# A change to a kernel

A Trainium2 kernel in raw Bass. Each change is traced through the code before it is run; then its result is given, and at the end why.

## The inputs

From the reference program:

~~~python
D_MODEL = 1024
BATCH = 1
SEQ = 512
DEPTH = 1
DEC_BATCH = 8
DEC_SEQ = 8
PAST_LEN = 4096
PAGE_SIZE = 128
MIX_WIDTH = D_MODEL
SGU_WIDTH = MIX_WIDTH // 2
CONV_WIDTH = MIX_WIDTH - SGU_WIDTH
SGU_HEADS = 4
SGU_HEAD_DIM = SGU_WIDTH // SGU_HEADS
CHUNK = 128
CONV_K = 31
MEM_TOKENS = 256
X_HEADS = 4
X_HEAD_DIM = D_MODEL // X_HEADS
FFN_DIM = 4 * D_MODEL
IN_COLS = 2 * SGU_WIDTH + 2 * CONV_WIDTH
EPS = 1e-6
kernel_name = 'hymba_sgu_conformer_macaron_decoder_step'
_drawn_inputs = setup_inputs
def setup_inputs(seed: int = 0) -> dict:
    key = jax.random.key(seed)
    ks = iter(jax.random.split(key, 48))
    def nrm(shape, scale):
        return jax.random.normal(next(ks), shape, jnp.float32) * scale
    def gain(shape):
        return 1.0 + nrm(shape, 0.02)
    L = DEPTH
    d = D_MODEL
    return {
        'x_prompt': nrm((BATCH, SEQ, d), 1.0),
        'x_sample': nrm((DEC_BATCH, DEC_SEQ, d), 1.0),
        'mem_prompt': nrm((BATCH, MEM_TOKENS, d), 1.0),
        'cache_mem_k': nrm((L, DEC_BATCH, MEM_TOKENS, X_HEADS, X_HEAD_DIM), 1.0),
        'cache_mem_v': nrm((L, DEC_BATCH, MEM_TOKENS, X_HEADS, X_HEAD_DIM), 1.0),
        'state_conv': nrm((L, DEC_BATCH, CONV_K - 1, CONV_WIDTH), 0.5),
        'ffn1_g_pre': gain((L, d)),
        'ffn1_w_gate': nrm((L, d, FFN_DIM), d ** -0.5),
        'ffn1_w_up': nrm((L, d, FFN_DIM), d ** -0.5),
        'ffn1_w_down': nrm((L, FFN_DIM, d), FFN_DIM ** -0.5),
        'ffn1_g_post': gain((L, d)),
        'mix_g_pre': gain((L, d)),
        'mix_w_in': nrm((L, d, IN_COLS), d ** -0.5),
        'sgu_ln_g': gain((L, SGU_WIDTH)),
        'sgu_ln_b': nrm((L, SGU_WIDTH), 0.02),
        'sgu_w_s': nrm((L, SGU_HEADS, CHUNK, CHUNK), CHUNK ** -0.5),
        'sgu_b_s': 1.0 + nrm((L, SGU_HEADS, CHUNK), 0.02),
        'conv_w': nrm((L, CONV_K, CONV_WIDTH), CONV_K ** -0.5),
        'conv_b': nrm((L, CONV_WIDTH), 0.02),
        'conv_ln_g': gain((L, CONV_WIDTH)),
        'conv_ln_b': nrm((L, CONV_WIDTH), 0.02),
        'mix_w_out': nrm((L, MIX_WIDTH, d), MIX_WIDTH ** -0.5),
        'mix_g_post': gain((L, d)),
        'mem_g': gain((L, d)),
        'xattn_g_pre': gain((L, d)),
        'xattn_w_q': nrm((L, d, X_HEADS * X_HEAD_DIM), d ** -0.5),
        'xattn_w_k': nrm((L, d, X_HEADS * X_HEAD_DIM), d ** -0.5),
        'xattn_w_v': nrm((L, d, X_HEADS * X_HEAD_DIM), d ** -0.5),
        'xattn_w_o': nrm((L, X_HEADS * X_HEAD_DIM, d), (X_HEADS * X_HEAD_DIM) ** -0.5),
        'xattn_g_post': gain((L, d)),
        'ffn2_g_pre': gain((L, d)),
        'ffn2_w_gate': nrm((L, d, FFN_DIM), d ** -0.5),
        'ffn2_w_up': nrm((L, d, FFN_DIM), d ** -0.5),
        'ffn2_w_down': nrm((L, FFN_DIM, d), FFN_DIM ** -0.5),
        'ffn2_g_post': gain((L, d)),
    }
def setup_inputs(seed=0):
    import zlib
    import numpy as np
    out = dict(_drawn_inputs(seed))
    spreads = {}
    factors = {'ffn1_g_pre': 3.885,
     'ffn1_g_post': 5.909,
     'sgu_ln_g': 8.091,
     'sgu_ln_b': 8.57,
     'sgu_b_s': 4.702,
     'conv_b': 4.197,
     'conv_ln_g': 7.084,
     'conv_ln_b': 8.0,
     'mix_g_post': 4.064,
     'mem_g': 2.911,
     'xattn_g_pre': 4.992,
     'xattn_g_post': 18.973,
     'ffn2_g_pre': 28.985,
     'ffn2_g_post': 47.087}
    for name, (base, spread) in spreads.items():
        noise = np.random.default_rng([zlib.crc32(name.encode()), seed]).standard_normal(out[name].shape)
        drawn = base * np.exp(spread * noise) if base else spread * noise
        out[name] = __import__('jax').numpy.asarray(drawn.astype(out[name].dtype))
    for name, factor in factors.items():
        out[name] = (out[name] * factor).astype(out[name].dtype)
    return out
~~~

## The kernel

This version passes the check below. Parts that the changes do not touch are left out, as marked.

~~~python
from contextlib import ExitStack
import concourse.bass as bass
from concourse import mybir
F32 = mybir.dt.float32
F32R = mybir.dt.float32r
ACT = mybir.ActivationFunctionType
ALU = mybir.AluOpType
AX_X = mybir.AxisListType.X
ds = bass.ds
PARTS = 2
PDT = F32R
PRODUCTS = [(0, 0), (0, 1), (1, 0)]
P = 128
D = 1024
KT = D // P
FFN = 4096
# ... lines 17 to 19 left out
T = SEQ + NB * DEC
HALF = T // 2
FOLD = T // 4
SPANS = FFN // 512
# ... lines 24 to 34 left out
TT = 5
KH = KT // 2
PLAIN = 8
FFN_JOBS = 12 * SPANS
RAW = 2
P1, P5, P6, P2, P7, P4, P3 = range(7)
MO = {P3: 0, P2: 1, P1: 2, P7: 3, P5: 4, P6: 5, P4: 6}
def make_groups():
    found = []
    for span in range(1, SPANS):
# ... lines 45 to 47 left out
        kinds = (("gate", span, 0), ("down", span - 1, 0), ("down", span - 1, 1), ("up", span, 0), ("gate", span, 1), ("up", span, 1))
        found += [(*kind, of) for kind, of in zip(kinds, places)]
    return found + [("down", SPANS - 1, 0, (0, 1, 3)), ("down", SPANS - 1, 1, (2, 3, 0))]
# ... lines 51 to 56 stand in the diff
    for n, (kind, _, _, of) in enumerate(GROUPS):
        roles = ("x", "z", "y") if kind == "down" else ("x", "y")
# ... lines 59 to 66 left out
USES, GATES_BEFORE, GROUP_USES = make_places()
def token_tile(i):
    return i * P, (P if i < 4 else NB * DEC)
# ... lines 70 to 73 left out
        self.aux = {}
# ... lines 75 to 133 left out
def build(nc, a, out):
# ... lines 135 to 144 left out
    with ctx:
# ... lines 146 to 162 left out
        def sem(name):
            return ctx.enter_context(nc.semaphore(name))
        ident = sb("ident", [P, P])
        ones = sb("ones", [P, P])
# ... lines 167 to 179 left out
        bst, bag = small[:, 40:70], small[:, 70:80]
        vrs, rc = small[:, 80:85], small[:, 85:90]
# ... lines 182 to 195 stand in the diff
                   [("pT", [P, 8, SEQ], F32), ("kts", [P, 2, KT, MEM], F32)],
                   [("pT_", [P, 8, SEQ], F32), ("vx", [P, 2, MT, D], F32)],
                   [("vT", [P, KT, MEM], F32)],
                   [("xb", [P, 5 * PARTS * KH * HALF], PDT), ("ffn_x", [P, PARTS, KT, P], PDT)],
# ... lines 200 to 225 left out
        fsq, facc = ra["fsq"], ra["facc"]
# ... lines 227 to 230 left out
        STAGE = {"ffn1": 0, "ffn2": 1}
        memjunk = sil[:, :, :].rearrange("p a b -> p (a b)")[:, 0:D]
        gate_c, up_c = sq, sil
# ... lines 234 to 236 left out
        t1, t2, k1, k2 = slice(0, HALF), slice(HALF, T), slice(KH, KT), slice(0, KH)
# ... lines 238 to 261 left out
        slot_free = [sem(f"slot_free{i}") for i in range(4)]
        job_done = sem("job_done")
# ... lines 264 to 276 left out
        normed, turned_b, b_hi, b_lo = sem("normed"), sem("turned_b"), sem("b_hi"), sem("b_lo")
        a11_hi, q13_hi, q2_hi, a2_hi, q4_hi = (sem(x) for x in ("a11_hi", "q13_hi", "q2_hi", "a2_hi", "q4_hi"))
        a11_lo, q13_lo, q2_lo, a2_lo, q4_lo = (sem(x) for x in ("a11_lo", "q13_lo", "q2_lo", "a2_lo", "q4_lo"))
        q1_hi, q1_lo = sem("q1_hi"), sem("q1_lo")
# ... lines 281 to 292 stand in the diff
        for s, parts in (("pre", ("squared", "recip", "summed", "hi", "ready")),
                         ("post", ("squared", "recip", "added", "scaled", "done"))):
# ... lines 295 to 302 left out
        def normed_to(s, x, count):
# ... lines 304 to 306 left out
            before = int(s[-1]) - (2 if s[1] == "o" and x in ("squared", "added") else 1)
# ... lines 308 to 319 left out
        def slot(u):
            return slots[u % 4]
# ... lines 322 to 325 left out
        def aux(name):
            return slot(pl.aux[name][1])
# ... lines 328 to 346 left out
        def wait_use_freed(eng, u):
            eng.wait_ge(slot_free[u % 4], u // 4 + 1)
        def wait_freed(eng, name):
            wait_use_freed(eng, pl.aux[name][1])
        def free(ins, u):
            ins.then_inc(slot_free[u % 4], 1)
# ... lines 353 to 395 left out
        def group_use(name, n, role):
            return pl.base[name][1] + PLAIN + USES[n][role]
        def group_count(name, n):
            return NG * STAGE[name] + n + 1
        def group_jobs(name, n):
            return pl.base[name][0] + PLAIN + 2 * (n + 1)
        def is_kind(n, kind):
            return 0 <= n < NG and GROUPS[n][0] == kind
        def pair_of(n):
            return 2 * GROUPS[n][1] + GROUPS[n][2]
        def pair_count(name, pair):
            return 2 * SPANS * STAGE[name] + pair + 1
# ... lines 408 to 416 stand in the diff
        def quarters(tile):
            return tile[:, :, :].rearrange("p e (h t) -> p (e h) t", h=2)
# ... lines 419 to 442 left out
        def _(sp):
            def load_slab(s, src, down=False):
                if s >= RAW:
                    before = 2 * (s - RAW)
# ... lines 447 to 462 left out
            def load_ffn(name):
                s0 = pl.base[name][0] // 2
                gate, up = (w2[f"{name}_w_{x}"].rearrange("(t p) c -> p t c", p=P) for x in ("gate", "up"))
                down = w2[f"{name}_w_down"].rearrange("(s j r p) (o c) -> s o p r j c", j=2, r=2, p=P, c=512)
# ... lines 467 to 506 left out
        def _(pool):
# ... lines 508 to 528 left out
            def ffn(name):
                def sum_q2(n):
# ... lines 531 to 533 left out
                    nc.gpsimd.tensor_tensor(a11_of(s), a11_of(s), q13[:, 0], ALU.add).then_inc(q2_sum, 1)
                def sum_q4(n):
# ... lines 536 to 544 stand in the diff
                def subtract_p7(n):
                    pool.wait_ge(p7_copied, group_count(name, n))
                    pool.wait_ge(c22_done, group_count(name, n))
                    nc.gpsimd.tensor_tensor(f_part(n, 1, 0), f_part(n, 1, 0), part7[:, :, :], ALU.subtract).then_inc(f22_part, 1)
                sum_q2(0)
                sum_q4(0)
# ... lines 551 to 564 stand in the diff
                        nc.gpsimd.tensor_scalar(f[:, i], f[:, i], gain["ffn2_g_post"][i], None, ALU.mult).then_inc(y_gained, 1)
            ffn("ffn1")
            wait_aux(pool, "post1")
            nc.gpsimd.memset(glu[:, :, 0:LEFT], 0.0).then_inc(glu_zero, 1)
            pool.wait_ge(job_done, pl.base["glu0"][0])
# ... lines 570 to 573 left out
            pool.wait_ge(sv_b, TT)
# ... lines 575 to 609 left out
        def _(act):
            def prepare(J, products=None):
                if is_kv(J) or J >= pl.jobs:
                    return
                s = J // 2
                act.wait_ge(loaded[s % RAW], loaded_by(s))
                if products:
                    act.wait_ge(*products)
                elif last_user(J) is not None:
                    act.wait_ge(job_done, last_user(J) + 1)
                nc.scalar.activation(weights(J)[:, 0], raw[:, s % RAW, :, (J % 2) * P:(J % 2 + 1) * P], ACT.Copy)\
                    .then_inc(whi, 1)
# ... lines 622 to 684 left out
            def ffn(name, post, beside=None):
                J0, u0 = pl.base[name]
                def b_high(dst, src):
                    nc.scalar.activation(dst, src, ACT.Copy).then_inc(b_hi, 1)
                def conv_high(k, pair, made):
                    if pair >= 2:
                        act.wait_ge(job_done, group_jobs(name, 6 * (pair // 2 - 1) + 2))
                    else:
                        act.wait_ge(job_done, J0 + 4)
                    act.wait_ge(*made)
                    nc.scalar.activation(mo_place(k, 0, pair), mo_source(k), ACT.Copy).then_inc(mo_hi[k], 1)
# ... lines 696 to 738 left out
                def high_a2(n):
                    nc.scalar.activation(wu[:, P2:P4 + 1:P4 - P2, 0], a2_of(group_slab(name, n)), ACT.Copy).then_inc(a2_hi, 1)
                def high_q4(n):
                    act.wait_ge(q4_sum, group_count(name, n))
                    nc.scalar.activation(wu[:, P3, 0], a11_of(group_slab(name, n)), ACT.Copy).then_inc(q4_hi, 1)
# ... lines 744 to 765 stand in the diff
                    elif adds(n):
# ... lines 767 to 772 stand in the diff
                    nc.scalar.activation(dst, x_of(n), ACT.Copy).then_inc(p6_copied, 1)
                def copy_p7(n):
                    if adds(n - 1):
                        act.wait_ge(f22_part, down_count(name, n - 1))
                    elif adds(n):
                        act.wait_ge(c22_done, group_count(name, n - 1))
                    act.wait_ge(p7_done, group_count(name, n))
                    if is_kind(n, "down") and not adds(n):
                        ins = nc.scalar.activation(f_part(n, 1, 0), x_of(n), ACT.Copy, scale=-1.0)
                    else:
                        ins = nc.scalar.activation(part_of(n, part7, 0), x_of(n), ACT.Copy)
                    ins.then_inc(p7_copied, 1)
                def silu_c21(n):
# ... lines 786 to 799 stand in the diff
                def conv_late(n):
                    pair = pair_of(n)
                    conv_high("2", pair, (c12_mul, gated_count(name, pair)))
                    conv_high("4", pair, (s4_sum, pair_count(name, pair)))
                def first_group():
                    act.wait_ge(job_done, J0 + 7)
# ... lines 806 to 810 left out
                    act.wait_ge(job_done, J0 + 8)
# ... lines 812 to 817 left out
                    conv_high("4", 1, (s4_sum, pair_count(name, 1)))
                    high_a11(1)
                    high_q4(0)
# ... lines 821 to 847 stand in the diff
                            act.wait_ge(mo_lo["2"], pair_count(name, 2 * SPANS - 1))
                            beside()
                    if is_kind(n, "gate"):
# ... lines 851 to 858 left out
                    if more:
                        act.wait_ge(job_done, group_jobs(name, n))
                        high_q4(n + 1)
                def square_rows(i):
                    nc.scalar.activation(fsq[:, i], f[:, i], ACT.Square).then_inc(f_squared, 1)
                def square_part(m, half):
                    dst = fsq[:, 4:8, :].rearrange("p (q m) (h t) -> p m h q t", m=2, h=2)[:, m, half]
                    nc.scalar.activation(dst, f_part(NG - 1, m, half), ACT.Square).then_inc(f_squared, 1)
                def gain_rows(dst, tile, cols):
                    nc.scalar.activation(dst[:, cols], f[:, tile, cols], ACT.Copy, scale=gain["ffn2_g_post"][tile])\
# ... lines 869 to 900 stand in the diff
                first_pair()
# ... lines 902 to 905 left out
                behind = J0 + FFN_JOBS
# ... lines 907 to 1044 left out
            def project(job, post, beside=None):
                behind = pl.base[job][0] + KT
# ... lines 1047 to 1137 left out
        def _(dve):
            V = nc.vector
            def prepare(J):
                if is_kv(J) or J >= pl.jobs:
                    return
                s = J // 2
                dve.wait_ge(whi, prepared(J) + 1)
                V.tensor_tensor(weights(J)[:, 1], raw[:, s % RAW, :, (J % 2) * P:(J % 2 + 1) * P],
                                weights(J)[:, 0].bitcast(F32), ALU.subtract).then_inc(wlo, 1)
# ... lines 1147 to 1161 left out
            def post_norm(post, g, pre=None, gpre=None, dst=n, behind=None):
# ... lines 1163 to 1170 left out
                def added(t):
# ... lines 1172 to 1205 left out
            def ffn(name, post, g_pre, beside=None):
                J0, u0 = pl.base[name]
# ... lines 1208 to 1210 left out
                def conv_low(k, pair):
                    dve.wait_ge(mo_hi[k], pair_count(name, pair))
                    V.tensor_tensor(mo_place(k, 1, pair), mo_source(k), mo_place(k, 0, pair).bitcast(F32), ALU.subtract)\
                        .then_inc(mo_lo[k], 1)
# ... lines 1215 to 1291 left out
                def low_a11(n):
                    dve.wait_ge(a11_hi, group_count(name, n))
                    V.tensor_tensor(wu[:, P1, 1], a11_of(group_slab(name, n)), wu[:, P1, 0].bitcast(F32), ALU.subtract)\
                        .then_inc(a11_lo, 1)
# ... lines 1296 to 1303 left out
                def low_a2(n):
                    dve.wait_ge(a2_hi, group_count(name, n))
                    V.tensor_tensor(wu[:, P2:P4 + 1:P4 - P2, 1], a2_of(group_slab(name, n)),
                                    wu[:, P2:P4 + 1:P4 - P2, 0].bitcast(F32), ALU.subtract).then_inc(a2_lo, 1)
                def low_q4(n):
                    dve.wait_ge(q4_hi, group_count(name, n))
                    V.tensor_tensor(wu[:, P3, 1], a11_of(group_slab(name, n)), wu[:, P3, 0].bitcast(F32), ALU.subtract)\
# ... lines 1311 to 1321 stand in the diff
                    V.tensor_tensor(c_of(n)[:, 1, t2], slot(group_use(name, n, "x"))[:, 1, 0:HALF], part7[:, 0], ALU.add)\
                        .then_inc(c22_done, 1)
                def take_c12(n):
                    u = group_use(name, n, "x")
                    dve.wait_ge(p6_copied, group_count(name, n))
# ... lines 1327 to 1336 stand in the diff
                    dve.wait_ge(c22_done, group_count(name, n))
                    V.scalar_tensor_tensor(out=up_c[:, 1, t2], in0=up_c[:, 1, t2], scalar=-1.0, in1=gate_c[:, 1, t2],
                                           op0=ALU.mult, op1=ALU.mult).then_inc(c22_mul, 1)
                def multiply_c21(n):
                    pair = pair_of(n)
                    dve.wait_ge(c21_silu, gated_count(name, pair))
                    dve.wait_ge(p4_done, group_count(name, n))
# ... lines 1344 to 1354 stand in the diff
                    sum_6(pair)
                def late_sum(n):
                    pair = pair_of(n)
                    multiply_c12(n)
                    dve.wait_ge(c12_mul, gated_count(name, pair))
                    sum_4(pair)
                def bank(n, role):
# ... lines 1362 to 1373 stand in the diff
                    elif GROUPS[n][1] > 1:
                        dve.wait_ge(f22_part, down_count(name, n - 6) if n < NG - 2 else down_count(name, n - 5))
                    dve.wait_ge(p5_done, group_count(name, n))
                    V.tensor_tensor(f_part(n, 1, 0), f_part(n, 1, 0), bank(n, "z"), ALU.subtract).then_inc(c22_done, 1)
                def take_x(n):
                    u = group_use(name, n, "x")
                    dve.wait_ge(p4_done, group_count(name, n))
                    if adds(n):
                        free(V.tensor_tensor(f_part(n, 1, 1), f_part(n, 1, 1), bank(n, "x"), ALU.subtract), u)
                    else:
# ... lines 1384 to 1390 stand in the diff
                    dve.wait_ge(job_done, group_jobs(name, n))
                    free(V.tensor_tensor(f_part(n, 0, 0), bank(n, "z"), f_part(n, 0, 0), ALU.add), u)
                def first_group():
# ... lines 1394 to 1397 left out
                    dve.wait_ge(q1_hi, STAGE[name] + 1)
                    V.tensor_tensor(wu[:, P5, 1], q13[:, 0], wu[:, P5, 0].bitcast(F32), ALU.subtract).then_inc(q1_lo, 1)
# ... lines 1400 to 1418 left out
                def group(n):
                    more, down, up = n + 1 < NG, is_kind(n, "down"), is_kind(n, "up")
                    turn = is_kind(n - 1, "up") and n - 1 != LAST_UP
                    if n and more:
# ... lines 1423 to 1503 stand in the diff
                for n in range(NG - 1):
                    group(n)
                last_group(NG - 1, J0 + FFN_JOBS if name == "ffn1" else None)
# ... lines 1507 to 1751 left out
        def _(pe):
# ... lines 1753 to 1787 left out
            def turn(name, tiles):
# ... lines 1789 to 1817 left out
            def sum_squares(name, first=None, second=None):
                wait_slot(pe, pl.aux[name][1])
                pe.wait_ge(*normed_to(name, "added", KT - 2))
# ... lines 1821 to 1825 left out
                if second:
                    second()
# ... lines 1828 to 1841 stand in the diff
                       + [((0, t), (1, t - 1)) for t in range(3, KT - 1)] + [((0, KT - 1),)],
                       [(1, KT - 2), (1, KT - 1)] + [(2, t) for t in range(2, KT)])
# ... lines 1844 to 1877 left out
            def ffn(name, pre):
                J0, u0 = pl.base[name]
# ... lines 1880 to 1884 left out
                def count(n):
                    return group_count(name, n)
                def wait_place(n, role):
                    u = group_use(name, n, role)
                    wait_slot(pe, u)
                    before = GATES_BEFORE[n][role]
                    if before is not None:
                        pe.wait_ge(c21_silu, gated_count(name, pair_of(before)))
# ... lines 1893 to 1895 left out
                def x_of(n):
                    return slot(group_use(name, n, "x"))
                def z_of(n):
                    return slot(group_use(name, n, "z")) if is_kind(n, "down") else slot(group_use(name, n, "x"))[:, 1:2]
                def y_of(n):
                    return slot(group_use(name, n, "y"))
                def product(n, p, dst, start, marks, pairs=(0, 1)):
# ... lines 1903 to 1906 left out
                    last = len(steps) * len(PRODUCTS) - 1
                    for i, (q, unit, x, opens) in enumerate(steps):
                        for k, (wi, xi) in enumerate(PRODUCTS):
# ... lines 1910 to 1912 left out
                            ins = pe.matmul(dst[:, q, 0:HALF], wu[:, p, wi, unit], x[:, xi], start=begins, stop=bool(ends),
                                            skip_group_check=not (start and 0 in pairs))
# ... lines 1915 to 1921 left out
                def p5(n):
# ... lines 1923 to 1925 left out
                    if n:
                        pe.wait_ge(q13_lo, count(n))
                    else:
                        pe.wait_ge(q1_lo, STAGE[name] + 1)
                    product(n, P5, z_of(n), True, [p5_done])
                def p6(n):
                    pe.wait_ge(p1_copied, count(n))
# ... lines 1933 to 1956 stand in the diff
                    p7(n)
                    if n + 1 < NG:
                        p1(n + 1)
                    p4(n)
                    p3(n)
                    if n + 1 < NG:
                        p5(n + 1)
                def last_groups():
                    n, d = LAST_UP, LAST_UP + 1
                    before = pair_count(name, 2 * SPANS - 2)
# ... lines 1967 to 1984 left out
                    p2(d)
                    p7(d)
                    p1(d + 1)
# ... lines 1988 to 1994 stand in the diff
                        pe.wait_ge(b_lo, 8 * STAGE[name] + (4 if kt else 2))
                for i in range(4, 8):
                    job(name, i, operand, operand_ready if i == 4 else None)
                pe.wait_ge(b_lo, 8 * STAGE[name] + 8)
# ... lines 1999 to 2182 left out
            def rows_of_f(i):
                o, m = token_tile(i)
                if i == 0:
                    pe.wait_ge(y_gained, 12)
# ... lines 2187 to 2204 stand in the diff
                rows_of_h(i)
                rows_of_f(i)
# ... lines 2207 to 2230 left out
~~~

## The check

Each version is built for the chip and then run in the instruction-level simulator with its race detector on. The run must end, and the outputs must be finite and agree with the reference within bounds. A version can fail by a data race, a semaphore race, a deadlock, NaN or inf, wrong values, a read of memory that it has not written, or a refusal by the build. The simulator fills memory that was never written with NaN and refuses most reads of bytes that still belong to an earlier tile. The race detector takes semaphore waits and drains, with what follows from them, as order. Queue order serves between TensorE's matmuls and transposes, except in the row-tile case below; on another engine it does not order a compute instruction's write after an earlier compute instruction's read, whatever the distance. It also counts as data races, when nothing orders them, two engines on one PSUM bank and 32-partition quadrant, reads included; two matmuls from different row tiles of one tiling mode into one bank and quadrant; and two Pool instructions in which different Q7 cores both read or both write the same 16 partitions, the cores being counted from each operand's start partition. A wait on an engine's compute instruction covers its earlier compute instructions. Most reads of SBUF or PSUM bytes last written under another tensor's name are refused, padding included.

## Change 1, to the kernel above

~~~diff
--- before.py
+++ after.py
@@ -51,6 +51,7 @@
 GROUPS = make_groups()
 NG = len(GROUPS)
 LAST_UP = NG - 3
+EARLY_ADDS = 7
 def make_places():
     count, held = [0] * 4, [None] * 4
     uses, gates = [], []
@@ -182,14 +183,14 @@
         h = sb("h", [P, KT, T])
         raw = sb("raw", [P, RAW, KT, 256])
         rr = views("region_r", [("R", [P, T], F32), ("acc", [P, T], F32)],
-                   [("part1", [P, 2, HALF], F32), ("part6", [P, 2, HALF], F32)])
+                   [("part6", [P, 2, HALF], F32)])
         rw = views("region_w", [("wp", [P, 2, PARTS, KT, P], PDT), ("kT", [P, KT, MEM], F32), ("vtok", [P, MT, D], F32)],
                    [("wu", [P, 7, PARTS, KH, P], PDT), ("q13", [P, 2, KH, P], F32)],
                    [("wp_", [P, 2, PARTS, KT, P], PDT), ("b12", [P, PARTS, KH, HALF], PDT)],
                    [("wpv", [P, 2, PARTS, KT, P], PDT), ("v5", [P, MT, D], F32)],
                    [("wp__", [P, 2, PARTS, KT, P], PDT), ("kT_", [P, KT, MEM], F32), ("memT", [P, KT, MEM], F32)],
                    [("wpx", [P, 2, PARTS, KT, P], PDT), ("mix_x", [P, PARTS, KT, P], PDT)])
-        R, acc, part1, part6 = (rr[k] for k in ("R", "acc", "part1", "part6"))
+        R, acc, part6 = (rr[k] for k in ("R", "acc", "part6"))
         wp, kT, vtok, wu, q13, b12, memT, v5 = (rw[k] for k in ("wp", "kT", "vtok", "wu", "q13", "b12", "memT", "v5"))
         above = PARTS * KT * T
         ra = views("region_a", [("nb", [P, 7, PARTS, KH, HALF], PDT)], [("n", [P, PARTS, KT, T], PDT)],
@@ -281,12 +282,12 @@
         q13_sum, q2_sum, q4_sum = (sem(x) for x in ("q13_sum", "q2_sum", "q4_sum"))
         p1_done, p5_done, p6_done, p2_done, p7_done, p4_done = (sem(f"p{i}_done") for i in (1, 5, 6, 2, 7, 4))
         p1_copied, p6_copied, p7_copied, c22_done = (sem(x) for x in ("p1_copied", "p6_copied", "p7_copied", "c22_done"))
-        c21_silu, c11_silu, c22_silu = (sem(x) for x in ("c21_silu", "c11_silu", "c22_silu"))
-        c11_mul, c12_mul, c21_mul, c22_mul = (sem(x) for x in ("c11_mul", "c12_mul", "c21_mul", "c22_mul"))
+        c21_silu, c11_silu, c22_silu, c12_silu = (sem(x) for x in ("c21_silu", "c11_silu", "c22_silu", "c12_silu"))
+        c12_mul, c21_mul, c22_mul = (sem(x) for x in ("c12_mul", "c21_mul", "c22_mul"))
         s75_sum, s6_sum, s4_sum = (sem(x) for x in ("s75_sum", "s6_sum", "s4_sum"))
         mo_hi = {k: sem(f"mo{k}_hi") for k in ("3", "2", "1", "756", "4")}
         mo_lo = {k: sem(f"mo{k}_lo") for k in ("3", "2", "1", "756", "4")}
-        f11_part, f12_part, f22_part = (sem(x) for x in ("f11_part", "f12_part", "f22_part"))
+        f12_part, f22_part = (sem(x) for x in ("f12_part", "f22_part"))
         f_squared, f_added = sem("f_squared"), sem("f_added")
         gated, mid_hi, mid_ready = sem("gated"), sem("mid_hi"), sem("mid_ready")
         sums = {}
@@ -408,9 +409,12 @@
         def gated_count(name, pair):
             return (2 * SPANS - 2) * STAGE[name] + pair - 1
         def down_count(name, n):
-            return (2 * SPANS - 2) * STAGE[name] + 2 * GROUPS[n][1] + GROUPS[n][2] - 1
+            return (2 * SPANS - 3) * STAGE[name] + 2 * GROUPS[n][1] + GROUPS[n][2] - 1
         def adds(n):
             return is_kind(n, "down") and GROUPS[n][1] > 0
+        def y_freed(name, n):
+            u = group_use(name, n, "y")
+            return slot_free[u % 4], u // 4 + 1
         def f_part(n, m, half):
             o = 4 * GROUPS[n][2]
             return f[:, o:o + 4, :].rearrange("p (q m) (h t) -> p m h q t", m=2, h=2)[:, m, half]
@@ -536,9 +540,6 @@
                     s = group_slab(name, n)
                     pool.wait_ge(q2_lo, group_count(name, n))
                     nc.gpsimd.tensor_tensor(a11_of(s), a12_of(s), a11_of(s), ALU.add).then_inc(q4_sum, 1)
-                def add_p1(n):
-                    pool.wait_ge(p1_copied, group_count(name, n))
-                    nc.gpsimd.tensor_tensor(f_part(n, 0, 1), f_part(n, 0, 1), part1[:, :, :], ALU.add).then_inc(f11_part, 1)
                 def add_p6(n):
                     pool.wait_ge(p6_copied, group_count(name, n))
                     nc.gpsimd.tensor_tensor(f_part(n, 0, 0), f_part(n, 0, 0), part6[:, :, :], ALU.add).then_inc(f12_part, 1)
@@ -551,14 +552,12 @@
                 for n in range(NG):
                     if n + 1 < NG:
                         sum_q2(n + 1)
-                    if adds(n):
+                    if adds(n) and n + 1 < NG:
                         add_p6(n)
                     if n + 1 < NG:
                         sum_q4(n + 1)
-                    if adds(n):
+                    if adds(n) and n + 1 < NG:
                         subtract_p7(n)
-                    if adds(n + 1):
-                        add_p1(n + 1)
                 if name == "ffn2":
                     pool.wait_ge(f_squared, 8 * STAGE[name] + 4)
                     for i in range(4):
@@ -744,22 +743,21 @@
                 def x_of(n):
                     x = slot(group_use(name, n, "x"))
                     return x[:, :, 0:HALF] if is_kind(n, "down") else x[:, 0, 0:HALF]
+                def y_of(n):
+                    y = slot(group_use(name, n, "y"))
+                    return y[:, :, 0:HALF] if is_kind(n, "down") else y[:, 0, 0:HALF]
                 def part_of(n, part, place):
                     return part[:, :, :] if is_kind(n, "down") else part[:, place]
                 def wait_f_free():
                     act.wait_ge(b_lo, 8 * (STAGE[name] + 1))
                 def copy_p1(n):
-                    if is_kind(n - 1, "gate") or is_kind(n - 1, "up"):
-                        wait_use_freed(act, group_use(name, n - 1, "y"))
-                    elif adds(n - 1):
-                        act.wait_ge(f11_part, down_count(name, n - 1))
+                    u = group_use(name, n, "y")
                     act.wait_ge(p1_done, group_count(name, n))
-                    if is_kind(n, "down") and not adds(n):
-                        wait_f_free()
-                        dst = f_part(n, 0, 1)
-                    else:
-                        dst = part_of(n, part1, 0)
-                    nc.scalar.activation(dst, x_of(n), ACT.Copy).then_inc(p1_copied, 1)
+                    act.wait_ge(slot_free[u % 4], u // 4)
+                    before = GATES_BEFORE[n]["y"]
+                    if before is not None:
+                        act.wait_ge(c21_silu, gated_count(name, pair_of(before)))
+                    nc.scalar.activation(y_of(n), x_of(n), ACT.Copy).then_inc(p1_copied, 1)
                 def copy_p6(n):
                     if adds(n - 1):
                         act.wait_ge(f12_part, down_count(name, n - 1))
@@ -767,6 +765,7 @@
                         wait_use_freed(act, group_use(name, n - 1, "x"))
                     act.wait_ge(p6_done, group_count(name, n))
                     if is_kind(n, "down") and not adds(n):
+                        wait_f_free()
                         dst = f_part(n, 0, 0)
                     else:
                         dst = part_of(n, part6, n % 2)
@@ -786,14 +785,22 @@
                     act.wait_ge(p4_done, group_count(name, n))
                     nc.scalar.activation(gate_c[:, 1, t1], slot(group_use(name, n, "x"))[:, 0, 0:HALF], ACT.Silu, scale=-1.0)\
                         .then_inc(c21_silu, 1)
+                def silu_c11(n):
+                    pair = pair_of(n)
+                    if pair > 2:
+                        act.wait_ge(*y_freed(name, n - 3 if pair % 2 else n - 1))
+                    else:
+                        act.wait_ge(job_done, J0 + PLAIN)
+                    act.wait_ge(p2_done, group_count(name, n))
+                    free(nc.scalar.activation(gate_c[:, 0, t1], y_of(n), ACT.Silu), group_use(name, n, "y"))
                 def silu_rest(n):
                     wait_use_freed(act, group_use(name, n, "x"))
-                    nc.scalar.activation(gate_c[:, 0], gate_c[:, 0], ACT.Silu).then_inc(c11_silu, 1)
+                    nc.scalar.activation(gate_c[:, 0, t2], gate_c[:, 0, t2], ACT.Silu).then_inc(c12_silu, 1)
                     act.wait_ge(c22_done, group_count(name, n))
                     nc.scalar.activation(gate_c[:, 1, t2], gate_c[:, 1, t2], ACT.Silu, scale=-1.0).then_inc(c22_silu, 1)
                 def conv_early(n):
                     pair = pair_of(n)
-                    conv_high("3", pair, (c11_mul, gated_count(name, pair)))
+                    conv_high("3", pair, y_freed(name, n))
                     conv_high("1", pair, (c22_mul, gated_count(name, pair)))
                 def conv_sums(n):
                     conv_high("756", pair_of(n), (s6_sum, pair_count(name, pair_of(n))))
@@ -821,27 +828,31 @@
                 def conv_sums_of(pair):
                     conv_high("756", pair, (s6_sum, pair_count(name, pair)))
                 def group(n):
-                    more = n + 1 < NG
+                    more, turn = n + 1 < NG, is_kind(n - 1, "up") and n - 1 != LAST_UP
                     copy_p6(n)
                     if is_kind(n - 1, "gate"):
                         silu_rest(n - 1)
-                    elif is_kind(n - 1, "up"):
-                        if n - 1 != LAST_UP:
-                            conv_sums(n - 1)
-                            conv_late(n - 1)
+                    if turn:
+                        conv_sums(n - 1)
                     if more:
                         high_q2(n + 1)
+                    if is_kind(n, "gate"):
+                        silu_c11(n)
                     copy_p7(n)
                     if more:
                         act.wait_ge(p7_done, group_count(name, n))
                         high_q13(n + 1)
-                        if n != LAST_UP:
+                        if n != LAST_UP and not is_kind(n, "down"):
                             copy_p1(n + 1)
+                    if turn:
+                        conv_late(n - 1)
                     if is_kind(n, "up"):
                         conv_early(n)
                     if more:
                         act.wait_ge(p4_done, group_count(name, n))
                         high_a2(n + 1)
+                        if is_kind(n, "down"):
+                            copy_p1(n + 1)
                     if n == NG - 2:
                         warm(ACT.Sqrt)
                         if beside:
@@ -869,32 +880,28 @@
                         .then_inc(y_gained, 1)
                 def last_group(n, behind):
                     first = n - 1
-                    copy_p6(n)
                     if behind:
                         prepare(behind, (p5_done, group_count(name, n)))
                     for role in ("y", "x", "z"):
                         wait_use_freed(act, group_use(name, first, role))
                     act.wait_ge(f22_part, down_count(name, first))
-                    for i in range(2):
-                        square_rows(i)
-                    copy_p7(n)
-                    for i in range(2, 4):
+                    for i in range(4):
                         square_rows(i)
                     wait_use_freed(act, group_use(name, n, "y"))
                     square_part(0, 1)
-                    act.wait_ge(f22_part, down_count(name, n))
+                    act.wait_ge(p7_copied, group_count(name, n))
                     square_part(1, 0)
                     if behind:
                         prepare(behind + 1, (p4_done, group_count(name, n)))
                     else:
                         for q in range(2):
                             gain_rows(sil[:, q], 4 + 2 * q, t2)
+                    wait_use_freed(act, group_use(name, n, "z"))
+                    square_part(0, 0)
                     wait_use_freed(act, group_use(name, n, "x"))
                     square_part(1, 1)
-                    wait_use_freed(act, group_use(name, n, "z"))
-                    square_part(0, 0)
                     if not behind:
-                        for k, half in ((6, t1), (7, t2)):
+                        for k, half in ((6, t1), (8, t2)):
                             act.wait_ge(f_squared, 8 * STAGE[name] + k)
                             for q in range(2):
                                 gain_rows(f[:, 5 + 2 * q], 5 + 2 * q, half)
@@ -1311,11 +1318,6 @@
                         .then_inc(q4_lo, 1)
                 def c_of(n):
                     return up_c if is_kind(n, "up") else gate_c
-                def take_c11(n):
-                    u = group_use(name, n, "y")
-                    dve.wait_ge(p1_copied, group_count(name, n))
-                    dve.wait_ge(p2_done, group_count(name, n))
-                    free(V.tensor_tensor(c_of(n)[:, 0, t1], slot(u)[:, 0, 0:HALF], part1[:, 0], ALU.add), u)
                 def take_c22(n):
                     dve.wait_ge(p7_copied, group_count(name, n))
                     dve.wait_ge(p5_done, group_count(name, n))
@@ -1327,10 +1329,10 @@
                     dve.wait_ge(job_done, group_jobs(name, n))
                     free(V.tensor_tensor(c_of(n)[:, 0, t2], slot(u)[:, 1, 0:HALF], part6[:, n % 2], ALU.add), u)
                 def multiply_c11(n):
-                    pair = pair_of(n)
-                    dve.wait_ge(c11_silu, gated_count(name, pair))
-                    wait_use_freed(dve, group_use(name, n, "y"))
-                    V.tensor_tensor(up_c[:, 0, t1], up_c[:, 0, t1], gate_c[:, 0, t1], ALU.mult).then_inc(c11_mul, 1)
+                    dve.wait_ge(*y_freed(name, n - 1))
+                    dve.wait_ge(p2_done, group_count(name, n))
+                    u = group_use(name, n, "y")
+                    free(V.tensor_tensor(up_c[:, 0, t1], slot(u)[:, 0, 0:HALF], gate_c[:, 0, t1], ALU.mult), u)
                 def multiply_c22(n):
                     pair = pair_of(n)
                     dve.wait_ge(c22_silu, gated_count(name, pair))
@@ -1344,11 +1346,12 @@
                     V.scalar_tensor_tensor(out=up_c[:, 1, t1], in0=slot(group_use(name, n, "x"))[:, 0, 0:HALF], scalar=-1.0,
                                            in1=gate_c[:, 1, t1], op0=ALU.mult, op1=ALU.mult).then_inc(c21_mul, 1)
                 def multiply_c12(n):
+                    dve.wait_ge(c12_silu, gated_count(name, pair_of(n)))
                     wait_use_freed(dve, group_use(name, n, "x"))
                     V.tensor_tensor(up_c[:, 0, t2], up_c[:, 0, t2], gate_c[:, 0, t2], ALU.mult).then_inc(c12_mul, 1)
                 def early_sums(n):
                     pair = pair_of(n)
-                    dve.wait_ge(c11_mul, gated_count(name, pair))
+                    dve.wait_ge(*y_freed(name, n))
                     dve.wait_ge(c22_mul, gated_count(name, pair))
                     dve.wait_ge(c21_mul, gated_count(name, pair))
                     sum_75(pair)
@@ -1362,12 +1365,12 @@
                     return slot(group_use(name, n, role))[:, :, 0:HALF]
                 def take_y(n):
                     u = group_use(name, n, "y")
+                    dve.wait_ge(p2_done, group_count(name, n))
                     if adds(n):
-                        dve.wait_ge(f11_part, down_count(name, n))
+                        free(V.tensor_tensor(f_part(n, 0, 1), bank(n, "y"), f_part(n, 0, 1), ALU.add), u)
                     else:
-                        dve.wait_ge(p1_copied, group_count(name, n))
-                    dve.wait_ge(p2_done, group_count(name, n))
-                    free(V.tensor_tensor(f_part(n, 0, 1), bank(n, "y"), f_part(n, 0, 1), ALU.add), u)
+                        dve.wait_ge(b_lo, 8 * (STAGE[name] + 1))
+                        free(V.tensor_copy(f_part(n, 0, 1), bank(n, "y")), u)
                 def take_p5(n):
                     if not adds(n):
                         dve.wait_ge(p7_copied, group_count(name, n))
@@ -1384,7 +1387,7 @@
                         free(V.tensor_scalar(f_part(n, 1, 1), bank(n, "x"), -1.0, None, ALU.mult), u)
                 def take_z(n):
                     u = group_use(name, n, "z")
-                    if adds(n):
+                    if adds(n) and n < NG - 1:
                         dve.wait_ge(f12_part, down_count(name, n))
                     else:
                         dve.wait_ge(p6_copied, group_count(name, n))
@@ -1423,81 +1426,92 @@
                         sum_q13(n + 1)
                     if turn:
                         late_sum(n - 1)
+                        conv_low("756", pair_of(n - 1))
                     if adds(n):
                         take_p5(n)
                     if down:
                         take_y(n)
-                    else:
-                        take_c11(n)
-                    if turn:
-                        conv_low("756", pair_of(n - 1))
+                    if up:
+                        multiply_c11(n)
                     if more:
                         low_q2(n + 1)
-                    if turn:
-                        conv_low("2", pair_of(n - 1))
-                        conv_low("4", pair_of(n - 1))
                     if down and not adds(n):
                         take_p5(n)
                     elif not down:
                         take_c22(n)
                     if up:
-                        multiply_c11(n)
                         multiply_c22(n)
                     if more:
                         low_q13(n + 1)
+                    if turn:
+                        conv_low("2", pair_of(n - 1))
+                        conv_low("4", pair_of(n - 1))
+                    if n == LAST_UP:
+                        conv_low("1", pair_of(n))
                     if up:
-                        conv_low("3", pair_of(n))
-                        conv_low("1", pair_of(n))
+                        multiply_c21(n)
+                    if down:
+                        take_x(n)
                     if more and n != LAST_UP:
                         low_a2(n + 1)
                     if up:
-                        multiply_c21(n)
                         early_sums(n)
                     if n == LAST_UP:
                         conv_low("756", pair_of(n))
+                        take_c12(n)
+                        late_sum(n)
                         low_a2(n + 1)
-                    elif n + 2 < NG:
+                        for k in ("2", "4", "3"):
+                            conv_low(k, pair_of(n))
                         low_a11(n + 2)
-                    if down:
-                        take_x(n)
-                        take_z(n)
                     else:
-                        take_c12(n)
-                    if n == LAST_UP:
-                        late_sum(n)
-                        conv_low("2", pair_of(n))
-                        conv_low("4", pair_of(n))
-                        low_a11(n + 2)
+                        if up:
+                            for k in ("3", "1"):
+                                conv_low(k, pair_of(n))
+                        if n + 2 < NG:
+                            low_a11(n + 2)
+                        if down:
+                            take_z(n)
+                        else:
+                            take_c12(n)
                     if more:
                         low_q4(n + 1)
-                added = [9 * STAGE[name]]
+                added = [EARLY_ADDS * STAGE[name]]
+                def take_second(n):
+                    dve.wait_ge(f12_part, down_count(name, n - 5))
+                    dve.wait_ge(p6_done, group_count(name, n))
+                    V.tensor_tensor(f_part(n, 0, 0), f_part(n, 0, 0), bank(n, "x"), ALU.add).then_inc(p6_copied, 1)
+                def take_third(n):
+                    dve.wait_ge(c22_done, group_count(name, n))
+                    dve.wait_ge(p7_done, group_count(name, n))
+                    V.tensor_tensor(f_part(n, 1, 0), f_part(n, 1, 0), bank(n, "x"), ALU.subtract).then_inc(p7_copied, 1)
                 def add_rows(cols, k, place, start=None):
                     dve.wait_ge(f_squared, 8 * STAGE[name] + k)
-                    if added[0] > 9 * STAGE[name]:
+                    if added[0] > EARLY_ADDS * STAGE[name]:
                         dve.wait_ge(f_added, added[0])
                     V.tensor_tensor(facc[:, cols], facc[:, cols] if start is None else fsq[:, start, cols], fsq[:, place, cols], ALU.add)\
                         .then_inc(f_added, 1)
                     added[0] += 1
                 def last_group(n, behind):
                     take_p5(n)
+                    take_second(n)
                     take_y(n)
                     if behind:
                         prepare(behind)
+                    take_third(n)
                     add_rows(slice(0, T), 2, 1, 0)
                     for i in (2, 3):
                         add_rows(slice(0, T), i + 1, i)
+                    for i in (4, 6):
+                        add_rows(t2, 5, i)
+                    take_z(n)
+                    for i in (5, 7):
+                        add_rows(t1 if behind else slice(0, 2 * P), 6, i)
+                    take_x(n)
+                    if behind:
+                        prepare(behind + 1)
                     if beside:
                         beside()
-                    for i in (4, 6):
-                        add_rows(t2, 5, i)
-                    take_x(n)
-                    for i in (5, 7):
-                        add_rows(t1, 6, i)
-                    take_z(n)
-                    for i in (5, 7):
-                        add_rows(t2, 7, i)
-                    if behind:
-                        prepare(behind + 1)
                 first_pair()
                 second_pair()
                 first_group()
@@ -1828,14 +1842,15 @@
                 spread_out(name)
             def sum_rest(name):
                 wait_slot(pe, pl.aux[name][1])
-                pe.wait_ge(f_added, 9 * (STAGE["ffn1"] + 1))
+                pe.wait_ge(f_added, EARLY_ADDS * (STAGE["ffn1"] + 1))
                 fold_in(name, facc, True, True)
-                pe.wait_ge(f_squared, 8 * (STAGE["ffn1"] + 1))
-                for i in (4, 6):
-                    for j in range(2):
-                        ins = pe.matmul(aux(name)[j * 32:(j + 1) * 32, 0, 0:FOLD], ones[:, 0:32],
-                                        fsq[:, i, j * FOLD:(j + 1) * FOLD], start=False, stop=i == 6,
-                                        skip_group_check=True)
+                for tiles, strips, count in (((4, 6), (0, 1), 7), ((5, 7), (2, 3), 8)):
+                    pe.wait_ge(f_squared, 8 * STAGE["ffn1"] + count)
+                    for i in tiles:
+                        for j in strips:
+                            ins = pe.matmul(aux(name)[j * 32:(j + 1) * 32, 0, 0:FOLD], ones[:, 0:32],
+                                            fsq[:, i, j * FOLD:(j + 1) * FOLD], start=False, stop=i == tiles[1],
+                                            skip_group_check=True)
                 ins.then_inc(filled, 1)
                 spread_out(name)
             ABREAST = ([((0, 0), (1, 0), (2, 0)), ((0, 1), (1, 1)), ((0, 2), (2, 1))]
@@ -1933,24 +1948,24 @@
                     pe.wait_ge(q2_lo, count(n))
                     product(n, P6, x_of(n), False, [p6_done])
                 def p2(n):
-                    wait_place(n, "y")
+                    pe.wait_ge(p1_copied, count(n))
                     wait_hidden(n, "2")
                     pe.wait_ge(a2_lo, count(n))
-                    product(n, P2, y_of(n), True, [p2_done])
+                    product(n, P2, y_of(n), False, [p2_done])
                 def p7(n):
                     pe.wait_ge(p6_copied, count(n))
                     if n == 0:
                         pe.wait_ge(q13_lo, count(n))
                     product(n, P7, x_of(n), False, [p7_done])
-                def p4(n):
+                def p4(n, last=False):
                     pe.wait_ge(p7_copied, count(n))
                     wait_hidden(n, "4")
-                    product(n, P4, x_of(n), False, [p4_done])
-                def p3(n):
+                    product(n, P4, x_of(n), False, [job_done, p4_done] if last else [p4_done])
+                def p3(n, last=True):
                     pe.wait_ge(c22_done, count(n))
                     wait_hidden(n, "3")
                     pe.wait_ge(q4_lo, count(n))
-                    product(n, P3, z_of(n), False, [job_done, job_done])
+                    product(n, P3, z_of(n), False, [job_done, job_done] if last else [job_done])
                 def group(n):
                     p6(n)
                     p2(n)
@@ -1988,7 +2003,11 @@
                     p4(d)
                     p3(d)
                     p5(d + 1)
-                    group(d + 1)
+                    p6(d + 1)
+                    p2(d + 1)
+                    p7(d + 1)
+                    p3(d + 1, False)
+                    p4(d + 1, True)
                 jobs_normed(name, pre, 4, mid, ALONE if name == "ffn1" else LONG)
                 def operand_ready(kt):
                     if kt in (0, KH):
@@ -2187,18 +2206,23 @@
                 turn(f"yf{i}", [(flat(aux(f"yf{i}"))[0:m, kt * P:(kt + 1) * P], (sil[:, (kt - 4) // 2] if kt in (4, 6) else f[:, kt])[:, o:o + m])
                                 for kt in range(KT)])
             def sum_rows():
+                pe.wait_ge(f_added, EARLY_ADDS * (STAGE["ffn2"] + 1))
+                pe.wait_ge(f_squared, 8 * STAGE["ffn2"] + 7)
                 for i in range(TT):
                     o, m = token_tile(i)
-                    ins = pe.matmul(aux("post4")[0:m, 0, i:i + 1], facc[:, o:o + m], ones[:, 0:1], start=True, stop=True)
+                    if i == 2:
+                        pe.wait_ge(f_squared, 8 * STAGE["ffn2"] + 8)
+                    pe.matmul(aux("post4")[0:m, 0, i:i + 1], facc[:, o:o + m], ones[:, 0:1], start=True, stop=True)
                     late = min(HALF - o, m)
                     for tile in (4, 6) if late > 0 else ():
                         ins = pe.matmul(aux("post4")[0:late, 0, i:i + 1], fsq[:, tile, o:o + late], ones[:, 0:1],
                                         start=False, stop=tile == 6, skip_group_check=True)
+                    for tile in (5, 7) if i >= 2 else ():
+                        ins = pe.matmul(aux("post4")[0:m, 0, i:i + 1], fsq[:, tile, o:o + m], ones[:, 0:1],
+                                        start=False, stop=tile == 7, skip_group_check=True)
                 return ins
             rows_of_h(0)
             wait_slot(pe, pl.aux["post4"][1])
-            pe.wait_ge(f_added, 9 * (STAGE["ffn2"] + 1))
-            pe.wait_ge(f_squared, 8 * (STAGE["ffn2"] + 1))
             sum_rows().then_inc(filled, 1)
             rows_of_f(0)
             for i in range(1, TT):
~~~

### Trace

1. The diff, in order.
- `EARLY_ADDS = 7` is new. `part1` leaves region_r. `c11_mul` and `f11_part` go, and `c12_silu` comes.
- `down_count` uses stride `2*SPANS-3`. `y_freed` is new.
- Pool loses `add_p1`, and skips `add_p6` and `subtract_p7` for the last group.
- ACT `copy_p1` now writes the PSUM y bank. `silu_c11` is new. `conv_late` and some `copy_p1` calls move. `last_group` drops `copy_p6(n)` and `copy_p7(n)`, and reorders its squares.
- DVE loses `take_c11`. `multiply_c11` and `take_y` read y directly. Calls in `group` are reordered. `take_second` and `take_third` are new, and there are 7 `add_rows`.
- PE: `sum_rest` is split in two. `p2` uses start False. The last group runs p3 before p4. `sum_rows` takes tiles 5 and 7 as matmuls.

2. Does P2 add to the copied P1? ACT writes do not change the written bits, as the Trainium skill states under PSUM, so y's columns 0:HALF need bits set by an earlier matmul. Each group product covers `dst[:, q, 0:HALF]`. A start on such a bank sets those same columns again. The plain jobs use eight places, two per slot, before the groups; their matmul lines are left out. Nothing printed leaves a narrower set, so the suspicion does not stand.

3. Is y free when ACT writes it? `copy_p1` waits for `slot_free[u % 4] >= u // 4` and for `c21_silu` of a preceding gate, and p2 waits for `p1_copied`. For the last down, y's slot is that of x of the previous down. There `copy_p1(n + 1)` comes after `p4_done(n)`, and DVE's `take_x(n)` needs only `p4_done`, so no cycle appears. The other places are left out.

4. `y_freed(name, n - 3 if pair % 2 else n - 1)` looks reversed. A span block is gate0, down, down, up0, gate1, up1. Gate1 at index 4 waits on index 1, while gate_c is read by up0 at index 3. `silu_c11(4)` also waits for `p2_done(4)`. That p2 waited for `a2_lo(4)`, and `low_a2(4)` follows `multiply_c11(3)` on DVE, so the read is covered.
The other direction is `multiply_c11(3)`, which waits on `n - 1`, a down, while its gate is index 0. `p2_done(3)` follows `p1_copied(3)`, and ACT issues that copy after `silu_c11(0)`. This is ordered too.

5. Counts. SPANS = 8, so NG = 6*7+2 = 44. The adding downs number 14, or 13 without the last, and 2*8-3 = 13. `take_second(43)` waits on group 38, which is down (6,1), the same output half, so the index is right. For group 42, `down_count` is 14+0-1 = 13, which is reached. The adds are 1+2+2+2 = 7. `p6_copied` and `p7_copied` still get one increment per group, and the last comes from DVE.

6. Squares: 4 rows, then tiles 4,6 t2 (5), tiles 5,7 t1 (6), tiles 4,6 t1 (7), tiles 5,7 t2 (8). `sum_rest` takes strips 0,1 of 4,6 at 7 and strips 2,3 of 5,7 at 8, which match. In `sum_rows`, T = 576 and HALF = 288. Facc holds tiles 5,7 for columns 0:256, and the matmuls supply them for i >= 2. Tiles 4,6 are supplied below 288 and summed in facc from there. For i = 2, late = 32. Every term is counted once.

7. Last group on PE: p3 marks one `job_done`, and p4 marks `job_done, p4_done`. `take_z` needs job_done at 2*44 jobs past PLAIN, hence both. `take_x` needs p4_done. The total is unchanged.

8. Waits removed from ACT `last_group`. Before, `copy_p6(n)` waited for `p6_done` of group 43 ahead of `square_rows(0)`, and `copy_p7(n)` waited for `p7_done` ahead of rows 2 and 3. Now rows 0 to 3 follow y, x and z of group 42 being freed and `f22_part` of group 42. Do these imply that PE has finished with the bytes of fsq?
`fsq, facc = ra[...]` puts fsq in region_a, which also holds `nb`, seven operands of 2*4*288*4 = 9216 bytes. `above = PARTS*KT*T` is 36864 bytes, exactly four of them. If fsq stands there, rows 0 to 3 are MO place 4, the P5 operand, and rows 4 to 7 are place 5, P6. The view lines are left out, so the offset is an inference.

9. The order around it. PE runs p4(42), p3(42), p5(43), p6(43). z of group 42 is freed by `take_z(42)`, which waits for job_done from p3(42). It therefore says nothing of p5(43), which starts about then.
In ffn1, `prepare(behind, (p5_done, group_count(name, n)))` precedes the rows and makes ACT wait for p5(43). In ffn2 `behind` is None: `last_group(NG - 1, J0 + FFN_JOBS if name == "ffn1" else None)` on DVE shows the same split. No printed ACT wait then covers p5(43). `square_rows(0)` would write the P5 operand while PE streams it.

10. The partial squares: `square_part(0, 1)` follows y of group 43 being freed, hence p2 and before it p6, which PE issues in order. Place 5 is thus safe. `add_rows` on facc comes after `take_third`, behind `p7_done`.

11. `take_y` for a first span waits for `b_lo`, and `copy_p6` takes over `wait_f_free`, so f's first writes stay guarded. `conv_low` for "3" and "1" now follows `early_sums`. Whether those sums overwrite a source is in lines left out.

12. Forecast. The counts, written bits and slot orders hold. The weak place is ffn2's `square_rows`, which lost `p6_done` and kept nothing ordering it after p5(43). With fsq over nb this is an unordered write against a TensorE read. The overlap rests on an offset left out, so the data race is likely rather than certain.

Verdict before the run: it fails with a data race (chance of passing: 45 in 100).

### Result

The version passed the check.

## Why change 1 passed

A near version deadlocked:

~~~text
DeadlockException: Deadlock detected!
simulate(): machine quiescent with 10 timeline(s) still parked — deadlock:
  Core 0: DVE waits for ACT, ACT waits for DVE.
  Core 0: DVE is stuck at I-4684 (TensorTensor, kernel.py:1311): a2_hi (Sem155) is 2 and must be >= 3. ACT I-1198 (Activation, kernel.py:739) would add 1, but comes 1 instruction after I-1196, where ACT is stuck; 85 more instructions would add to it.
  Core 0: ACT is stuck at I-1196 (Activation, kernel.py:760): slot_free3 (Sem103) is 4 and must be >= 5. DVE I-4688 (TensorScalarPtr, kernel.py:1385) would add 1, but comes 2 instructions after I-4684, where DVE is stuck; 87 more instructions would add to it.
[cut]
~~~

From that version to this one (the hunks that bear on the fault; one other is left out):

~~~diff
--- before.py
+++ after.py
@@ -843,5 +843,5 @@
                         act.wait_ge(p7_done, group_count(name, n))
                         high_q13(n + 1)
-                        if n != LAST_UP:
+                        if n != LAST_UP and not is_kind(n, "down"):
                             copy_p1(n + 1)
                     if turn:
@@ -852,4 +852,6 @@
                         act.wait_ge(p4_done, group_count(name, n))
                         high_a2(n + 1)
+                        if is_kind(n, "down"):
+                            copy_p1(n + 1)
                     if n == NG - 2:
                         warm(ACT.Sqrt)
@@ -1449,4 +1451,6 @@
                     if up:
                         multiply_c21(n)
+                    if down:
+                        take_x(n)
                     if more and n != LAST_UP:
                         low_a2(n + 1)
@@ -1468,5 +1472,4 @@
                             low_a11(n + 2)
                         if down:
-                            take_x(n)
                             take_z(n)
                         else:
~~~

The easiest place to break was `copy_p1`. It writes the PSUM bank y of the next group, so it must wait for that slot's previous use: `act.wait_ge(slot_free[u % 4], u // 4)`. After the down group of the message, and before the last down, that use is the down group's own x, freed by `take_x`; the other places are left out.

The near version's message shows the cycle. ACT I-1196 is stuck on slot_free3, which is 4 and needs 5. By count this fits use 23, y of group 2, waiting on use 19, x of group 1. The free is DVE I-4688, the `TensorScalarPtr` of `take_x(1)`. It stands behind I-4684, `low_a2(2)`, which needs a2_hi to reach 3. `high_a2(2)`, I-1198, stands behind the stuck copy.

The passing version cuts both sides. ACT keeps the early copy only under `if n != LAST_UP and not is_kind(n, "down")`, and after a down issues `copy_p1(n + 1)` behind `high_a2(n + 1)`. DVE issues `take_x(n)` before `low_a2(n + 1)`. `take_x` then waits for `p4_done(n)`, which `high_a2(n + 1)` waits for anyway. By the code each cut opens the cycle through `high_a2` and `low_a2`. With the ACT cut alone, however, `low_a11(n + 2)` would still stand ahead of `take_x(n)` on DVE, and the ACT line that issues its `high_a11` is left out, so another cycle is not excluded. Neither cut alone is run.

The rule comes from the message and the code: an instruction stuck on its queue holds back the increments of those behind it.

On a chip. No chip run of this version is shown, and a pass in the simulator leaves that open.

The trace in hindsight. Steps 8 and 9 went wrong. Step 8 took "rows 0 to 3 are MO place 4, the P5 operand" from a guessed offset and from MO's numbers, without showing that the MO places lie in `nb` at all.

The printed code speaks against it. `make_groups` interleaves gate, up and down groups, so the gate and up operands and the down operands must be live together in separate bytes. `nb` has room for one set of seven, and its name and the `b_hi`, `b_lo` semaphores point, likely, to the gate and up set. If so, that set is no longer read once the last up group is done, and `square_rows(0)` need not wait for p5(43). Step 9 is right that ffn2 prints no such wait; the detector reported no race there.

Step 3 said "no cycle appears" after naming only `p4_done`. It omitted the pair that decides, `high_a2` and `low_a2`. The conclusion holds, but the order of `take_x` before `low_a2` was not checked. The counts in steps 5 to 7 recount correctly. Step 11 is too broad: for `LAST_UP`, `conv_low("1", pair_of(n))` stands ahead of `early_sums(n)`, and only "3" follows it.

To carry over. When an engine starts to write a buffer that another engine must first free, list what stands ahead of the free and behind the write on both queues. Before calling a lost wait a race, establish from the code which operand the overlapped bytes hold at that time.
